# A change to a kernel

A Trainium2 kernel in Tile. Each change is traced through the code before it is run; then its result is given, and at the end why.

## The inputs

From the reference program:

~~~python
D_MODEL = 1024
BATCH = 1
SEQ = 512
DEPTH = 1
DEC_BATCH = 1
DEC_SEQ = 2048
PAST_LEN = 128
POOL_WINDOWS = (2, 4, 8, 16)
POOL_GROUPS = len(POOL_WINDOWS)
POOL_WIDTH = D_MODEL // 2
POOL_GROUP_DIM = POOL_WIDTH // POOL_GROUPS
N_HEADS = 8
QK_NOPE_DIM = 64
QK_ROPE_DIM = 32
QK_HEAD_DIM = QK_NOPE_DIM + QK_ROPE_DIM
V_HEAD_DIM = 64
Q_LORA_RANK = 256
KV_LORA_RANK = 128
ATTN_WIDTH = N_HEADS * V_HEAD_DIM
MIX_WIDTH = POOL_WIDTH + ATTN_WIDTH
IN_PROJ_WIDTH = POOL_WIDTH + Q_LORA_RANK + KV_LORA_RANK + QK_ROPE_DIM
Q_BLOCK = 128
ROPE_THETA = 10000.0
D_FF = 2816
CONV_WIDTH = 3
EPS = 1e-6
kernel_name = 'hymba_pool_mla_convffn_encoder'
_drawn_inputs = setup_inputs
def setup_inputs(seed: int = 0) -> dict:
    key = jax.random.key(seed)
    ks = jax.random.split(key, 20)
    f32 = jnp.float32
    def normal(k, shape, scale):
        return jax.random.normal(k, shape, f32) * scale
    def gain(k, shape):
        return 1.0 + 0.02 * jax.random.normal(k, shape, f32)
    return {
        'x_prompt': normal(ks[0], (BATCH, SEQ, D_MODEL), 1.0),
        'x_sample': normal(ks[1], (DEC_BATCH, DEC_SEQ, D_MODEL), 1.0),
        'norm_mix_g': gain(ks[2], (DEPTH, D_MODEL)),
        'w_in': normal(ks[3], (DEPTH, D_MODEL, IN_PROJ_WIDTH), D_MODEL ** -0.5),
        'q_norm_g': gain(ks[4], (DEPTH, Q_LORA_RANK)),
        'w_uq': normal(ks[5], (DEPTH, Q_LORA_RANK, N_HEADS * QK_HEAD_DIM), Q_LORA_RANK ** -0.5),
        'kv_norm_g': gain(ks[6], (DEPTH, KV_LORA_RANK)),
        'w_ukv': normal(ks[7], (DEPTH, KV_LORA_RANK, N_HEADS * (QK_NOPE_DIM + V_HEAD_DIM)), KV_LORA_RANK ** -0.5),
        'w_pool': normal(ks[8], (DEPTH, POOL_GROUPS, POOL_GROUP_DIM, POOL_GROUP_DIM), POOL_GROUP_DIM ** -0.5),
        'pool_scale': gain(ks[9], (DEPTH, POOL_WIDTH)),
        'w_out': normal(ks[10], (DEPTH, MIX_WIDTH, D_MODEL), MIX_WIDTH ** -0.5),
        'norm_ffn_g': gain(ks[11], (DEPTH, D_MODEL)),
        'w_up': normal(ks[12], (DEPTH, D_MODEL, 2 * D_FF), D_MODEL ** -0.5),
        'conv_w': normal(ks[13], (DEPTH, CONV_WIDTH, 2 * D_FF), CONV_WIDTH ** -0.5),
        'conv_b': normal(ks[14], (DEPTH, 2 * D_FF), 0.02),
        'w_down': normal(ks[15], (DEPTH, D_FF, D_MODEL), D_FF ** -0.5),
        'final_norm_g': gain(ks[16], (D_MODEL,)),
    }
def setup_inputs(seed=0):
    import zlib
    import numpy as np
    out = dict(_drawn_inputs(seed))
    spreads = {}
    factors = {'norm_mix_g': 4.712,
     'q_norm_g': 8.0,
     'kv_norm_g': 8.0,
     'pool_scale': 4.962,
     'norm_ffn_g': 13.149,
     'conv_b': 13.503,
     'final_norm_g': 8.164}
    for name, (base, spread) in spreads.items():
        noise = np.random.default_rng([zlib.crc32(name.encode()), seed]).standard_normal(out[name].shape)
        drawn = base * np.exp(spread * noise) if base else spread * noise
        out[name] = jnp.asarray(drawn.astype(out[name].dtype))
    for name, factor in factors.items():
        out[name] = (out[name] * factor).astype(out[name].dtype)
    return out
~~~

## The kernel

This version passes the check below. Parts that the changes do not touch are left out, as marked.

~~~python
import math
from contextlib import ExitStack
import numpy as np
import concourse.bass as bass
import concourse.tile as tile
from concourse import bass_isa, mybir
from concourse.masks import make_identity
from concourse._compat import with_exitstack
F16 = mybir.dt.float16
F32 = mybir.dt.float32
F32R = mybir.dt.float32r
I32 = mybir.dt.int32
AF = mybir.ActivationFunctionType
ALU = mybir.AluOpType
AX = mybir.AxisListType
PSUM = bass.MemoryType.PSUM
DRAM = bass.MemoryType.DRAM
P = 128
D = 1024
KT = D // P
POOL_W = 512
# ... lines 22 to 35 left out
LN_SHIFT = math.log(2.0 ** 14)
SCORE_SCALE = 1.0 / math.sqrt(QKD)
VW = 130
# ... lines 39 to 41 left out
def encoder(ctx, tc, ins, outs, seq_names=("x_prompt", "x_sample")):
# ... lines 43 to 46 left out
    for name, out in zip(seq_names, outs):
        s = ins[name].shape[1]
        seqs.append(dict(x=ins[name][0], y=out[0], S=s, base=base, name=name))
        base += s
    NTOK = base
    DFF = ins["w_down"].shape[1]
    NF = DFF // P
    cpool = ctx.enter_context(tc.tile_pool(name="const", bufs=1))
    dram = ctx.enter_context(tc.tile_pool(name="dram", bufs=1, space=DRAM))
    def tp(name, bufs, side="left", **kw):
        return tc.tile_pool(name=name, bufs=bufs, side=side, reuse_waits="tile", **kw)
    def small(shape, name, dt=F32, p=cpool, **kw):
        return p.tile(shape, dt, name=name, **kw)
    ident = small([P, P], "ident")
# ... lines 61 to 69 stand in the diff
        n_scale[0] += 1
        i = n_scale[0]
        if p is cpool:
            tags = [f"p2c{i}", f"p2s{i}", f"p2i{i}"]
        else:
            tags = ["p2c", f"p2s{n}", f"p2i{n}"]
        c = p.tile([P, n], F32, name=f"p2c{i}", tag=tags[0], bufs=bufs)
        s = p.tile([P, n], F32, name=f"p2s{i}", tag=tags[1], bufs=bufs)
        inv = p.tile([P, n], F32, name=f"p2i{i}", tag=tags[2], bufs=bufs)
        dve.tensor_scalar(out=c, in0=m, scalar1=1e-30, scalar2=1e30, op0=ALU.max, op1=ALU.min)
        dve.tensor_scalar(out=c.bitcast(I32), in0=c.bitcast(I32), scalar1=0x7F800000, scalar2=None,
                          op0=ALU.bitwise_and)
        dve.tensor_scalar(out=inv, in0=c, scalar1=pow2(1 - k), scalar2=None, op0=ALU.mult)
        dve.reciprocal(s, inv)
# ... lines 84 to 91 left out
    def recip(name, a, k=1.0, p=cpool):
        o = p.tile(list(a.shape), F32, name=name)
        if k != 1.0:
            dve.tensor_scalar(out=o, in0=a, scalar1=1.0 / k, scalar2=None, op0=ALU.mult)
            dve.reciprocal(o, o)
        else:
            dve.reciprocal(o, a)
        return o
    def split(hi, lo, src, scale=1.0):
        splits((hi, lo, src, scale))
    def splits(*parts):
        for hi, _, src, scale in parts:
            if isinstance(scale, float):
                act.activation(hi, src, AF.Copy, scale=scale)
            else:
                act.activation(hi, src, AF.Identity, scale=scale)
        for hi, lo, src, scale in parts:
            if isinstance(scale, float) and scale == 1.0:
                dve.tensor_tensor(out=lo, in0=src, in1=hi, op=ALU.subtract)
            else:
                dve.scalar_tensor_tensor(out=lo, in0=src, scalar=scale, in1=hi, op0=ALU.mult, op1=ALU.subtract)
    def scale_in_place(src, scale):
        dve.tensor_scalar(out=src, in0=src, scalar1=scale, scalar2=None, op0=ALU.mult)
    def split_by_pool(hi, lo, src, scale):
        if scale is not None:
            scale_in_place(src, scale)
        act.activation(hi, src, AF.Copy)
        pool.tensor_tensor(out=lo, in0=src, in1=hi, op=ALU.subtract)
    def rsqrt_steps(p, t, name):
        n = t.shape[-1]
        r = p.tile([P, n], F32, name=f"r_{name}", tag=f"rs_r{n}")
        pool.tensor_tensor(out=r, in0=t, in1=neg_half[:, :n], op=ALU.pow)
        yield r
# ... lines 125 to 128 left out
        yield r
# ... lines 130 to 154 left out
    def load_head(s, h):
        S = s["S"]
        i = 0 if s is seqs[0] else 1
# ... lines 158 to 167 left out
    gT = small([P, 23], "gT")
    ctab = small([P, 4, 2 * NF], "ctab")
    chunks = []
    for s in seqs:
        n = s["S"] // CT
        for c in range(n):
            chunks.append(dict(s=s, c=c, a0=c * CT, last=c == n - 1, id=f"{s['name'][2]}{c}"))
    NC = len(chunks)
    with tp("wA", 1) as wA, tp("pA", 2) as pA, tc.manual_schedule():
# ... lines 177 to 182 left out
        gs = small([P, 19], "gs")
        edge = wA.tile([P, 4, 2 * HALO], F32, name="edge")
        def load_x(k):
# ... lines 186 to 189 left out
            ch["xt"] = pA.tile([P, NT, D], F32, name=f"x_{ch['id']}", tag="xt")
# ... lines 191 to 198 left out
        def norm_sq(p, src, name, xn, steps=None):
            ssq = p.tile([P, NT], F32, name=f"ssq_{name}", tag="ssq")
            for t in range(NT):
                if steps:
                    next(steps)
                if xn is src:
# ... lines 205 to 207 left out
                act.activation(junk, src[:, t, :], AF.Square, accum_out=ssq[:, t:t + 1])
# ... lines 209 to 212 left out
        def norm_steps(p, src, name, xn, ssq, by_act=False):
            dve.tensor_scalar(out=ssq, in0=ssq, scalar1=1.0 / D, scalar2=EPS, op0=ALU.mult, op1=ALU.add)
            steps = rsqrt_steps(p, ssq, name)
            yield next(steps)
            r = next(steps)
            if by_act:
                dve.tensor_scalar(out=r, in0=r, scalar1=1024.0, scalar2=None, op0=ALU.mult)
                for t in range(NT):
                    act.activation(xn[:, t, :], src[:, t, :], AF.Identity, scale=r[:, t:t + 1])
# ... lines 222 to 227 left out
        def norm_T(ps, xn, hT, name, kp, g0):
            tpt = ps.tile([P, 2, CT], F32, name=f"tp_{name}{kp}", tag="mm" if ps is psM else "tp")
            for j in range(2):
                k = 2 * kp + j
                for t in range(NT):
                    pe.transpose(tpt[:, j, t * P:(t + 1) * P], xn[:, t, k * P:(k + 1) * P], ident)
# ... lines 234 to 240 left out
        raw = rawS_cm.enter_context(tp("rawS", 1, "right"))
# ... lines 242 to 245 left out
        w_uq_r = raw.tile([P, 2, H * QKD], F32, name="w_uq_r")
        w_ukv_r = raw.tile([P, H, 2, 64], F32, name="w_ukv_r")
        w_pl_r = raw.tile([P, 4, P], F32, name="w_pl_r")
        grow = raw.tile([23, P], F32, name="grow")
        crow = raw.tile([2 * NF, 4, P], F32, name="crow")
        am = raw.tile([P, 16], F32, name="am")
        amp = raw.tile([P, 8], F32, name="amp")
        amr = small([P, 16], "amr")
# ... lines 254 to 275 left out
        def amax(col, src, axis=AX.X, dst=None):
            d = am if dst is None else dst
            dve.tensor_reduce(d[:, col:col + 1], src, axis=axis, op=ALU.max, apply_absolute_value=True)
        def all_max(a, b):
            pool.partition_all_reduce(amr[:, a:b], am[:, a:b], channels=P, reduce_op=bass_isa.ReduceOp.max)
        gps = psL.tile([P, LATW], F32, name="gps", tag="lat")
        pe.transpose(gps[:, :23], grow, ident[:23, :23])
# ... lines 283 to 289 left out
        def w_lat_max(k):
            amax(k, w_lat_r[:, 2 * k:2 * k + 2, :], AX.XY, dst=amp)
# ... lines 292 to 316 left out
        def splits_lat():
            for kp in range(4):
# ... lines 319 to 321 left out
                if kp in (2, 3):
                    yield
# ... lines 324 to 329 left out
        amax(4, w_up_r[:, 0:2, :], AX.XY, dst=amp)
        for _ in rows:
            pass
        amax(5, w_up_r[:, 2:4, :], AX.XY, dst=amp)
        rawL_cm.close()
        def lat(k, ts, hook=None):
# ... lines 336 to 341 left out
            for t in ts:
# ... lines 343 to 346 left out
                ch["lps"].append(lp)
# ... lines 348 to 354 left out
            for t in ts:
                lp = ch["lps"][t]
                for j, (c0, c1) in enumerate(((0, QL), (QL, QL + KVL))):
                    junk = pA.tile([P, D], F32, name=f"junkl_{ch['id']}{t}{j}", tag="junk", bufs=1)
                    act.activation(junk[:, c0:c1], lp[:, c0:c1], AF.Square,
# ... lines 360 to 362 left out
        def lat_norm(k):
# ... lines 364 to 370 left out
            for t in range(NT):
                lp = ch["lps"][t]
                act.activation(latn[:, t, 0:QL], lp[:, 0:QL], AF.Identity, scale=r2[:, 2 * t:2 * t + 1])
                act.activation(latn[:, t, QL:QL + KVL], lp[:, QL:QL + KVL], AF.Identity,
                               scale=r2[:, 2 * t + 1:2 * t + 2])
# ... lines 376 to 384 left out
            pool.tensor_tensor(out=krr[:, :, 0:16], in0=krr[:, :, 0:16], in1=kt_[:, :, 0:16], op=ALU.subtract)
            pool.tensor_tensor(out=krr[:, :, 16:32], in0=krr[:, :, 16:32], in1=kt_[:, :, 16:32], op=ALU.add)
            ch["krr"] = krr
        def split_up(a, b):
            for k in range(a, b):
                hi, lo = (w_in_s[:, k, i, 0:POOL_W] for i in range(2))
                if k % 2:
                    split_by_pool(hi, lo, w_up_r[:, k, :], None)
                else:
                    split(hi, lo, w_up_r[:, k, :], swu[:, 0:1])
# ... lines 395 to 398 left out
        for k in range(2, 4):
            amax(4 + k, w_up_r[:, 2 * k:2 * k + 2, :], AX.XY, dst=amp)
# ... lines 401 to 408 left out
        for k in range(4):
            pe.transpose(cps[:, k, :], crow[:, k, :], ident[:2 * NF, :2 * NF])
# ... lines 411 to 415 left out
        uzc = small([P, NT, 2], "uzc")
        uzo = small([P, NT, 2], "uzo")
# ... lines 418 to 427 left out
        def upool(k, m):
# ... lines 429 to 442 left out
            if j == 1:
                act.activation(u[:, 2 * mp:2 * mp + 2, HALO:HALO + CT], ups, AF.Copy, scale=pow2(-21))
        def lat_T(k, part):
            ch = chunks[k]
            id_, latn, s, a0 = ch["id"], ch["latn"], ch["s"], ch["a0"]
            if part == 0:
                ch["lT"] = pA2.tile([P, 3, 2, CT], F16, name=f"lT_{id_}", tag="lT", bufs=2)
            lT = ch["lT"]
            t_ = psA.tile([P, 2, CT], F32, name=f"tl_{id_}{part}", tag="tp")
            if part == 0:
                for j in range(2):
                    for t in range(NT):
                        pe.transpose(t_[:, j, t * P:(t + 1) * P], latn[:, t, j * P:(j + 1) * P], ident)
# ... lines 456 to 458 left out
            for t in range(NT):
                pe.transpose(t_[:, 0, t * P:(t + 1) * P], latn[:, t, QL:QL + KVL], ident)
                pe.transpose(t_[:RD, 1, t * P:(t + 1) * P], ch["krr"][:, t, :], ident)
# ... lines 462 to 464 left out
        def keys_values(k, part):
            ch = chunks[k]
            id_, lT, s, a0 = ch["id"], ch["lT"], ch["s"], ch["a0"]
            if part == 0:
# ... lines 469 to 485 left out
        def queries(k):
# ... lines 487 to 503 left out
            dve.tensor_tensor(out=qa, in0=qps, in1=ch["rc"][:, 0:1, :].to_broadcast([P, 2, CT]), op=ALU.mult)
# ... lines 505 to 514 left out
        def pool_sums(k, u, eng):
            ch = chunks[k]
            c, last, id_ = ch["c"], ch["last"], ch["id"]
            W = CT + 2 * HALO
            bufs_ = [pA2.tile([P, 4, W], F32, name=f"s{id_}_{j}", tag=f"s{j}", bufs=1) for j in range(2)]
            cur, lo, hi = u, 0, W
            for lev in range(4):
                nxt = bufs_[lev % 2]
                if lev == 0:
                    lo += 1
                    x, y = cur[:, lev:, lo - 1:hi - 1], cur[:, lev:, lo:hi]
                else:
                    d = 2 ** (lev - 1)
                    lo, hi = lo + d, hi - d
                    x, y = cur[:, lev:, lo - d:hi - d], cur[:, lev:, lo + d:hi + d]
                eng.tensor_tensor(out=nxt[:, lev:, lo:hi], in0=x, in1=y, op=ALU.add)
                cur = nxt
                yield
            mid = slice(HALO, HALO + CT)
            es = []
            for cond, a, e in ((c == 0, 0, 0), (last, CT - HALO, HALO)):
                if cond:
                    for j in range(2):
# ... lines 538 to 540 left out
                        es.append((j, a, tmp))
            for g, w in enumerate(WINDOWS):
                sm = bufs_[g % 2][:, g, mid]
                dve.scalar_tensor_tensor(out=sm, in0=sm, scalar=1.0 / w, in1=u[:, g, mid],
                                         op0=ALU.mult, op1=ALU.subtract)
                yield
            for j, a, tmp in es:
                dve.tensor_tensor(out=bufs_[j][:, j::2, HALO + a:2 * HALO + a], in0=tmp,
                                  in1=u[:, j::2, HALO + a:2 * HALO + a], op=ALU.subtract)
            pls = pA2.tile([P, 2, 4, CT], F16, name=f"pls_{id_}", tag="pls", bufs=1)
            ch["pls"] = pls
            for j in range(2):
                split(pls[:, 0, j::2, :], pls[:, 1, j::2, :], bufs_[j][:, j::2, mid])
                yield
# ... lines 555 to 566 left out
        def halo(k):
# ... lines 568 to 571 left out
            else:
# ... lines 573 to 575 left out
                to_sum.append(k - 1)
            if ch["last"]:
                dve.memset(u[:, :, CT + HALO:CT + 2 * HALO], 0.0)
                to_sum.append(k)
        to_sum, to_mix = [], []
        cur_sum = [None]
        def sums(n=99):
            for _ in range(n):
                if cur_sum[0] is None:
# ... lines 585 to 589 left out
                if next(g, 1) == 1:
                    cur_sum[0] = None
                    to_mix.append(x)
# ... lines 593 to 599 left out
        amax(6, w_ukv_r[:, :, 0, :], AX.XY)
        amax(7, w_ukv_r[:, :, 1, :], AX.XY)
        amax(8, uq_v[:, :, :, 0:ND], AX.XYZ)
        amax(9, uq_v[:, :, :, ND:QKD], AX.XYZ)
        amax(10, w_pl_r, AX.XY)
# ... lines 605 to 611 left out
        qm = small([P, 1], "qm")
# ... lines 613 to 623 left out
        def split_uq(k):
            src = uq_v[:, k]
            hi, lo = (w_uq_s[:, k, i, :] for i in range(2))
            split(v(hi, 0, 512, ND), v(lo, 0, 512, ND), src[:, :, 0:ND], swq[:, 0:1])
            splits(*((v(hi, c, c + P, HR), v(lo, c, c + P, HR), src[:, :, r:r + HR], swqb[:, 0:1])
# ... lines 629 to 665 left out
        cs = recip("cs", qk_f, SCORE_SCALE)
        iswp = recip("iswp", swp)
        rho = small([P, 4], "rho")
# ... lines 669 to 717 left out
        lat_T(k, 1)
        keys_values(k - 1, 1)
        sums(4)
        sums()
        keys_values(k, 0)
        keys_values(k, 1)
        queries(k)
        mix()
        psA_cm.close()
    wC = out_ctx.enter_context(tp("wC", 1))
    w_o = wC.tile([P, 9, D], F32, name="w_o")
    iswo = wC.tile([P, 1], F32, name="iswo")
# ... lines 730 to 736 stand in the diff
            nc.sync.dma_start(w_o[:, m + 1, :], wo[:, m, :])
            yield
        for m in range(8):
            f = rho[:, m:m + 1] if m < 4 else ikv[:, 0:1]
            dve.tensor_copy(f2[:, m:m + 1], f)
            yield
            for hf in range(2):
                dve.tensor_reduce(am2[:, 2 * m + hf:2 * m + hf + 1], w_o[:, m + 1, hf * 512:hf * 512 + 512], axis=AX.X,
                                  op=ALU.max, apply_absolute_value=True)
                yield
            am_ = am2[:, 2 * m:2 * m + 2]
# ... lines 748 to 756 stand in the diff
        yield
        for m in range(2):
            yield from split_w_out(m, 4)
    def split_w_out(m, n=2):
        w = D // n
        for j in range(n):
            c = slice(j * w, j * w + w)
            split(w_o_part(m, 0)[:, c], w_o_part(m, 1)[:, c], w_o[:, m + 1, c], f2[:, m:m + 1])
            yield
    pCa = out_ctx.enter_context(tp("pCa", 2))
    psS_cm = ExitStack()
    psS = psS_cm.enter_context(tp("psS", 6, space=PSUM))
# ... lines 769 to 777 left out
    def c_oT(k, mp, n=2, ps=None):
# ... lines 779 to 785 left out
        if ps is None:
            ps = psY.tile([P, 2, CT], F32, name=f"tpo_{id_}{mp}", tag="tp")
        m0 = mp * n
        for j in range(n):
            for t in range(NT):
                pe.transpose(ps[:, j, t * P:(t + 1) * P], ch["ot"][:, t, (m0 + j) * P:(m0 + j + 1) * P], ident)
        split(mat[:, 0, m0:m0 + n, :], mat[:, 1, m0:m0 + n, :], ps)
    def c_mm(ch, t, nn, m, ps):
        for i, (a, b) in enumerate(THREE):
            pe.matmul(ps, ch["mpt" if m < 4 else "mat"][:, a, m % 4, t * P:(t + 1) * P],
                      w_o_part(m, b)[:, nn * 512:(nn + 1) * 512],
                      start=m == 0 and i == 0, stop=m == 7 and i == 2)
    with tp("pB", 2) as pB, tp("psX", 1, "right", space=PSUM) as psX, \
         tp("psT", 1, "right", space=PSUM) as psT, tc.manual_schedule():
        kq[1] = pB
        ones_f = pB.tile([P, 256], F32, name="ones_f", tag="mr2")
        dve.memset(ones_f, 1.0)
        ones2 = pB.tile([P, P], F32R, name="ones2", bufs=1)
# ... lines 804 to 809 stand in the diff
            nkt = S // P
            nq = min(2, nkt) if nkt <= 4 else 1
            w = nq * P
            assert nkt * w <= 2048
            n = 512 // w
            banks = [(t, min(t + n, nkt)) for t in range(0, nkt, n)]
            ne = min(3, len(banks))
            for h in range(H):
                for q0 in range(0, S, w):
                    units.append(dict(s=s, h=h, q0=q0, nq=nq, w=w, nkt=nkt, banks=banks, early=range(ne),
                                      late=range(ne, len(banks)), first=q0 == 0, st={}))
        heads = [(s, h) for s in seqs for h in range(H)]
        state = {}
        nbank = [0]
        def bank(name):
            nbank[0] += 1
            return (psS if nbank[0] % 7 else psT).tile([P, 512], F32, name=name, tag="st")
        def st_scores(i, b):
            u = units[i]
            s, h, w = u["s"], u["h"], u["w"]
            if u["first"] and b == 0:
                j = [x for x in range(len(heads)) if heads[x][0] is s and heads[x][1] == h][0]
# ... lines 832 to 834 left out
            st = u["st"][b] = bank(f"st_{i}_{b}")
            t0, t1 = u["banks"][b]
            for t in range(t0, t1):
                for n, (x, y) in enumerate(THREE):
                    pe.matmul(st[:, (t - t0) * w:(t - t0 + 1) * w], kt[:, x, t * P:(t + 1) * P],
                              qt[:, y, u["q0"]:u["q0"] + w], start=n == 0 and t == t0, stop=n == 2,
                              skip_group_check=True)
        def st_max(i, b):
            u = units[i]
            w = u["w"]
            t0, t1 = u["banks"][b]
            st = u["st"][b]
            if t1 - t0 == 4:
                if b == 0:
                    u["mx3"] = pB.tile([P, P, 3], F32, name=f"mx3_{i}", tag="mx3")
                if b == 3:
                    u["mx2"] = pB.tile([P, P], F32, name=f"mx2_{i}", tag="mx2")
                dve.tensor_reduce(u["mx2"] if b == 3 else u["mx3"][:, :, b], st.rearrange("p (t q) -> p q t", q=w),
                                  axis=AX.X, op=ALU.max)
            elif b:
                for t in range(2):
                    dve.tensor_tensor(out=u["mx"][:, :w], in0=st[:, t * w:(t + 1) * w], in1=u["mx"][:, :w], op=ALU.max)
            else:
                u["mx"] = pB.tile([P, 256], F32, name=f"mx_{i}", tag="mx")
                dve.tensor_reduce(u["mx"][:, :w], st[:, :(t1 - t0) * w].rearrange("p (t q) -> p q t", q=w), axis=AX.X,
                                  op=ALU.max)
        def st_fold(i):
            u = units[i]
# ... lines 863 to 883 stand in the diff
            nq = u["nq"]
            mc = pB.tile([P, 2], F32, name=f"mc_{i}", tag="mc")
            m = mc[:, 0:nq]
            dve.tensor_reduce(m, u["xp"].rearrange("p (j k) -> p j k", j=nq), axis=AX.X, op=ALU.max)
            hi, lo = p3[:, 0:nq, :, 0], p3[:, 0:nq, :, 1]
            mb = m.rearrange("p (j o) -> p j o", o=1).to_broadcast([P, nq, 4])
# ... lines 890 to 905 stand in the diff
            w = u["w"]
            t0, t1 = u["banks"][b]
            n = t1 - t0
            r = slice(32 * b, 32 * b + 2)
            pe.matmul(u["st"][b][:, :n * w].rearrange("p (t q) -> p t q", q=w), ones2[r, :],
                      u["mr"][r, :w].rearrange("p (o q) -> p o q", o=1).to_broadcast([2, n, w]), start=False,
                      stop=True, skip_group_check=True, tile_position=(32 * b, 0))
        def cols(u, b):
            t0, t1 = u["banks"][b]
            return slice(t0 * u["w"], t1 * u["w"])
        def st_exp(i, b):
            u = units[i]
# ... lines 918 to 934 stand in the diff
        def st_lo(i, b):
            u = units[i]
            c = cols(u, b)
            pool.tensor_tensor(out=u["pl"][:, c], in0=u["pf"][:, c], in1=u["ph"][:, c], op=ALU.subtract)
        def st_pv(i, part):
# ... lines 940 to 946 stand in the diff
            jobs = [(j, t) for j in range(nq) for t in range(nkt)]
            n = len(jobs)
            parts = PARTS
            for j, t in jobs[parts[part] * n // 16:parts[part + 1] * n // 16]:
                c0 = t * w + j * P
                pe.matmul(op[:, j, 0:129], u["ph"][:, c0:c0 + P], V[:, k0 + t, h, 0:129], start=t == 0, stop=False)
                pe.matmul(op[:, j, 64:129], u["pl"][:, c0:c0 + P], V[:, k0 + t, h, 64:129], start=False,
                          stop=t == nkt - 1)
        def st_out(i):
            u = units[i]
            s, h, nq, op = u["s"], u["h"], u["nq"], u["op"]
            qi = u["q0"] // P
            grp = qi // 4
            key = ("t", s["base"], h, grp)
            if key not in state:
                state[key] = pB.tile([P, 4, VW], F32, name=f"t_{i}", tag="tacc")
            tt = state[key]
            act.activation(tt[:, qi % 4:qi % 4 + nq, 0:129], op[:, 0:nq, 0:129], AF.Copy)
            if (qi + nq) % 4 == 0 or (qi + nq) * P == s["S"]:
                n = qi % 4 + nq
                pool.tensor_tensor(out=tt[:, :n, 64:128], in0=tt[:, :n, 64:128], in1=tt[:, :n, 0:64], op=ALU.add)
        def st_out2(i):
            u = units[i]
            s, h, nq = u["s"], u["h"], u["nq"]
            qi = u["q0"] // P
            grp = qi // 4
            tt = state["t", s["base"], h, grp]
            if (qi + nq) % 4 == 0 or (qi + nq) * P == s["S"]:
                n = qi % 4 + nq
                ri = pB.tile([P, 4], F32, name=f"ri_{i}", tag="ri")
                dve.reciprocal(ri[:, :n], tt[:, :n, 128])
                okey = ("o", s["base"], h // 2, grp)
                if h % 2 == 0:
                    state[okey] = pB.tile([P, 4, P], F32, name=f"o_{i}", tag="opair", bufs=5)
                ot = state[okey]
                b0 = (h % 2) * 64
                dve.tensor_tensor(out=ot[:, :n, b0:b0 + 64], in0=tt[:, :n, 64:128],
                                   in1=ri[:, :n].rearrange("p (n o) -> p n o", o=1).to_broadcast([P, n, 64]), op=ALU.mult)
                if h % 2 == 1:
                    r0 = grp * 512
# ... lines 987 to 995 stand in the diff
                if (t, nn) not in ps_first:
                    ps_first[t, nn] = psS.tile([P, 512], F32, name=f"ps_C0{t}{nn}", tag="st")
                c_mm(chunks[0], t, nn, m, ps_first[t, nn])
        def run(fn, k, *a):
            if 0 <= k < NU:
                fn(k, *a)
        def some(fn, k, bs):
            if 0 <= k < NU:
                for b in bs:
                    if b < len(units[k]["banks"]):
                        fn(k, b)
# ... lines 1007 to 1029 stand in the diff
            l3=lambda i: some(st_lo, i, [3]),
# ... lines 1031 to 1043 stand in the diff
            for x in order.split():
                step[x](i)
            if i >= NU // 4 and i % 4 in (0, 1):
                next(prep, None)
            if i == NU - 8:
                for _ in prep:
                    pass
# ... lines 1051 to 1072 stand in the diff
    ups, downs = [x[0] for x in blocks], [x[1] for x in blocks]
    CMAX = 512
    BMAX = max(sum(n for _, _, n in b) for b in downs)
    NCH = max(len(b) for b in ups + downs)
    NTM = CMAX // P
    PIECES = [(p0, min(8, NF - p0)) for p0 in range(0, NF, 8)]
    w_up = ins["w_up"][0].rearrange("(k p) f -> p k f", p=P)
    w_dn = ins["w_down"][0].rearrange("(f p) d -> p f d", p=P)
    ffn_ctx = ExitStack()
    pW = ffn_ctx.enter_context(tp("pW", 3, "right"))
    pE = ffn_ctx.enter_context(tp("pE", 2, "right"))
    pH = ffn_ctx.enter_context(tp("pH", NCH, "right"))
# ... lines 1085 to 1096 left out
    def load_h2(bi, ci):
# ... lines 1098 to 1107 left out
        h2.append((t.rearrange("p (k r) t -> p k r t", r=2)[:, :, :, a - a0:hi - a0], hi - a, a == 0, last))
# ... lines 1109 to 1113 left out
    def load_up(bi, f):
        raws = []
        for side in range(2):
            col = f + side * NF
            wr = pW.tile([P, KT, P], F32, name=f"wr_{bi}_{f}_{side}", tag="wr")
            nc.sync.dma_start(wr, w_up[:, :, col * P:(col + 1) * P])
            raws.append(wr)
# ... lines 1121 to 1123 left out
    def prep_up(bi, f, raws, ws):
        if bi == 0:
            am = pE.tile([P, 2], F32, name=f"wam_{f}", tag="wam")
            for side, wr in enumerate(raws):
                dve.tensor_reduce(am[:, side:side + 1], wr, axis=AX.XY, op=ALU.max, apply_absolute_value=True)
            ar = pE.tile([P, 2], F32, name=f"war_{f}", tag="war")
            pool.partition_all_reduce(ar, am, channels=P, reduce_op=bass_isa.ReduceOp.max)
            yield
            sc, inv = pow2_scale(ar, 15, p=pE)
            dve.tensor_copy(sF2[:, :, f], sc)
            for side in range(2):
                c = cw2[:, :, side, f:f + 1]
                dve.tensor_scalar(out=c, in0=c, scalar1=inv[:, side:side + 1], scalar2=None, op0=ALU.mult)
        for side, wr in enumerate(raws):
            col = f + side * NF
            w = pW.tile([P, KT, 2, P], F16, name=f"ws_{bi}_{f}_{side}", tag="ws", bufs=4)
            split(w[:, :, 0, :], w[:, :, 1, :], wr, sF[:, col:col + 1])
            ws.append(w)
            yield
    def up_chunk(bi, f, ci, ws, h2, gm, hook=None):
# ... lines 1144 to 1146 left out
        for side in range(2):
            col = f + side * NF
            ps = psU_[0].tile([P, 512], F32, name=f"up_{bi}_{f}_{ci}_{side}", tag="u")
            m = 0
            for k in range(KT):
                if hook and (side, k) == (0, 2):
                    hook()
                for x, y in THREE:
                    pe.matmul(ps[:, :ncol], ws[side][:, k, x, :], ht[:, k, y, :ncol],
                              start=m == 0, stop=m == 3 * KT - 1)
                    m += 1
            c = pE.tile([P, CMAX], F32, name=f"c_{bi}_{f}_{ci}_{side}", tag=f"c{side}",
                        bufs=2 if side == 0 else NCH + 1)
            act.activation(c[:, :n], ps[:, :n], AF.Identity, scale=cw[:, 1, col:col + 1], bias=ctab[:, 3, col:col + 1])
# ... lines 1161 to 1171 left out
            cc.append(c)
# ... lines 1173 to 1175 left out
        dve.tensor_reduce(gm[:, ci:ci + 1], gf[:, :n], axis=AX.X, op=ALU.max, apply_absolute_value=True)
        return gf
    def up_scale(bi, f, gm):
        gmx = pE.tile([P, 1], F32, name=f"gmx_{bi}_{f}", tag="gmx")
        dve.tensor_reduce(gmx, gm[:, :len(ups[bi])], axis=AX.X, op=ALU.max)
# ... lines 1181 to 1191 left out
    def g_scale(bi, nm, f0, f1, rr):
        imx = pE.tile([P, 1], F32, name=f"imx{nm}_{bi}", tag="imx")
        dve.tensor_reduce(imx, invG[:, f0:f1], axis=AX.X, op=ALU.max)
        imr = pE.tile([P, 1], F32, name=f"imr{nm}_{bi}", tag=f"imr{nm}")
        pool.partition_all_reduce(imr, imx, channels=P, reduce_op=bass_isa.ReduceOp.max)
        sM = pE.tile([P, 1], F32, name=f"sM{nm}_{bi}", tag="sM")
        dve.reciprocal(sM, imr)
        dve.tensor_scalar(out=rr[:, f0:f1], in0=invG[:, f0:f1], scalar1=sM[:, 0:1], scalar2=None, op0=ALU.mult)
        return imr
    def load_down(bi, d):
        raws = []
        for pi, (p0, pn) in enumerate(PIECES):
            wr = pW.tile([P, 8, P], F32, name=f"wd_{bi}_{d}_{pi}", tag="wr")
            nc.sync.dma_start(wr[:, :pn, :], w_dn[:, p0:p0 + pn, d * P:(d + 1) * P])
            raws.append(wr)
        return raws
    def max_down(d, raws):
        am = pE.tile([P, 4], F32, name=f"dam_{d}", tag="dam")
        for pi, (p0, pn) in enumerate(PIECES):
            dve.tensor_reduce(am[:, pi:pi + 1], raws[pi][:, :pn, :], axis=AX.XY, op=ALU.max, apply_absolute_value=True)
        am1 = pE.tile([P, 1], F32, name=f"dam1_{d}", tag="dam1")
        dve.tensor_reduce(am1, am[:, :len(PIECES)], axis=AX.X, op=ALU.max)
        ar = pE.tile([P, 1], F32, name=f"dar_{d}", tag="dar")
        pool.partition_all_reduce(ar, am1, channels=P, reduce_op=bass_isa.ReduceOp.max)
# ... lines 1216 to 1220 left out
    def split_down(bi, d, raws, rr, f0, f1, out):
        if f0 >= f1:
            return
        fs = pE.tile([P, NF], F32, name=f"fs_{bi}_{d}_{f0}", tag="fs")
        dve.tensor_scalar(out=fs[:, f0:f1], in0=rr[:, f0:f1], scalar1=sD[:, d:d + 1], scalar2=None, op0=ALU.mult)
        for f in range(f0, f1):
            pi, fi = divmod(f, 8)
            if fi == 0:
                out.append(pW.tile([P, 8, 2, P], F16, name=f"wds_{bi}_{d}_{pi}", tag="ws", bufs=4))
            w = out[pi]
            split(w[:, fi, 0, :], w[:, fi, 1, :], raws[pi][:, fi, :], fs[:, f:f + 1])
    def down_mm(bi, d, ci, w, f0, f1, acc, hooks=()):
        s, a, n = downs[bi][ci]
        o = sum(x[2] for x in downs[bi][:ci])
        for f in range(f0, f1):
            part = int(f == NF - 1)
            if f in (0, NF - 1):
                acc[part] = psU_[0].tile([P, 512], F32, name=f"dn{part}_{bi}_{d}_{ci}", tag="u")
            if f in hooks:
                run_post()
            for x, y in THREE:
                pe.matmul(acc[part][:, :n], w[f // 8][:, f % 8, x, :], G_[0][:, f, y, o:o + n],
                          start=f in (0, NF - 1) and (x, y) == (0, 0), stop=f >= NF - 2 and (x, y) == (1, 0))
    def down_sum(bi, d, ci, acc, ysc):
        n = downs[bi][ci][2]
        yt = pE.tile([P, CMAX], F32, name=f"yt_{bi}_{d}_{ci}", tag="c0")
        act.activation(yt[:, :n], acc[0][:, :n], AF.Identity, scale=ysc[0][:, 0:1])
# ... lines 1248 to 1250 left out
    def down_post(bi, d, ci, yt, ys, ssq):
        nt = downs[bi][ci][2] // P
        yp = psY.tile([P, 4, P], F32, name=f"yp_{bi}_{d}_{ci}", tag="tp")
        for t in range(nt):
            pe.transpose(yp[:, t, :], yt[:, t * P:(t + 1) * P], ident)
        dst = ys[ci][:, :nt, d * P:(d + 1) * P]
        dve.tensor_tensor(out=dst, in0=yp[:, :nt, :], in1=dst, op=ALU.add)
        for t in range(nt):
            act.activation(yp[:, t, :], ys[ci][:, t, d * P:(d + 1) * P], AF.Square, accum_out=ssq[ci][:, t, d:d + 1])
# ... lines 1260 to 1263 left out
    def gained(y, d, eng):
        g = fng[:, d * P:(d + 1) * P].rearrange("p (o c) -> p o c", o=1).to_broadcast([P, y.shape[1], P])
        eng.tensor_tensor(out=y, in0=y, in1=g, op=ALU.mult)
# ... lines 1267 to 1273 left out
    def final_norm(bi, ci, ys, ssq):
# ... lines 1275 to 1278 left out
        dve.tensor_reduce(sq[:, :nt], ssq[ci][:, :nt, :], axis=AX.X, op=ALU.add)
# ... lines 1280 to 1282 left out
        parts = 2 if end else 1
        w = D // parts
        for t in range(nt):
            for j in range(parts):
                c = slice(j * w, j * w + w)
                y = ys[ci][:, t, c]
                if t % 2:
                    act.activation(y, y, AF.Identity, scale=r[:, t:t + 1])
# ... lines 1291 to 1294 left out
    with tp("pC", 2) as pC, tc.manual_schedule():
        dve.tensor_scalar(out=i2, in0=sg2, scalar1=1024.0, scalar2=None, op0=ALU.mult)
        dve.reciprocal(i2, i2)
# ... lines 1298 to 1307 left out
        def c_add(ch, t, ps):
            xt = ch["xt"]
            for nn in range(2):
                c = slice(nn * 512, (nn + 1) * 512)
                dve.scalar_tensor_tensor(out=xt[:, t, c], in0=ps[t, nn], scalar=iswo[:, 0:1], in1=xt[:, t, c],
                                         op0=ALU.mult, op1=ALU.add)
        def c_norm(k):
# ... lines 1315 to 1324 left out
            for t in range(NT):
# ... lines 1326 to 1328 left out
                act.activation(rows[:, t, :, 0, :], x, AF.Copy)
                pool.tensor_tensor(out=rows[:, t, :, 1, :], in0=x, in1=rows[:, t, :, 0, :], op=ALU.subtract)
                nc.sync.dma_start(s["h2"][a0 + t * P:a0 + (t + 1) * P, :], rows[:, t].rearrange("p k r c -> p (k r c)"))
        gB = pC.tile([P, D], F32, name="gB", bufs=1)
        nc.scalar.dma_start(gB, ins["norm_ffn_g"].to_broadcast([P, D]))
        c_load(0)
        c_load(1)
        for k in range(NC):
# ... lines 1337 to 1347 left out
            else:
                pss = {(t, nn): psS.tile([P, 512], F32, name=f"ps_C{k}{t}{nn}", tag="st")
# ... lines 1350 to 1352 left out
                for t in range(NT):
                    for nn in range(2):
                        for m in range(8):
                            if m % 4 == 0:
# ... lines 1357 to 1359 left out
                                if k == NC - 2 and sl == 2:
                                    prep = prep_up(0, 0, raws, nxt)
                                if k == NC - 2 and sl % 2 == 0:
                                    next(prep, None)
# ... lines 1364 to 1379 left out
    with tp("pG", 1) as pG, tc.manual_schedule():
        G_[0] = pG.tile([P, NF, 2, BMAX], F16, name="G")
        fng = pG.tile([P, D], F32, name="fng")
        nc.scalar.dma_start(fng, ins["final_norm_g"].rearrange("(o d) -> o d", o=1).to_broadcast([P, D]))
# ... lines 1384 to 1386 left out
        for bi, (up, dn) in enumerate(blocks):
            nb = len(up)
            rr = pE.tile([P, NF], F32, name=f"rr_{bi}", tag="rr")
            for f in range(NF):
# ... lines 1391 to 1399 left out
                prep = iter(()) if last else prep_up(bi, f + 1, raws, nxt)
                if gfs:
                    next(prep, None)
                for ci in range(len(gfs), nb):
                    gfs.append(up_chunk(bi, f, ci, ws, h2, gm, run_post))
                    if bi and f == 0 and ci == 0:
                        raws = load_up(bi, 1)
                        prep = prep_up(bi, 1, raws, nxt)
                        continue
                    if not last:
                        run_all(prep)
                        continue
                    if ci == 0:
                        imA = g_scale(bi, "A", 0, NF - 1, rr)
# ... lines 1414 to 1421 left out
                run_all(prep)
# ... lines 1423 to 1426 left out
            imB = g_scale(bi, "B", NF - 1, NF, rr)
# ... lines 1428 to 1433 left out
            for ci, (s, a, n) in enumerate(dn):
                t = pH.tile([P, NTM, D], F32, name=f"y_{bi}_{ci}", tag="hy")
                nc.sync.dma_start(t[:, :n // P, :], s["x1"][a:a + n, :].rearrange("(t p) d -> p t d", p=P))
                ys.append(t)
                ssq.append(pE.tile([P, NTM, KT], F32, name=f"ssq_{bi}_{ci}", tag=f"fssq{ci}", bufs=1))
            h2.clear()
            for d in range(KT):
                w, dws = dws, []
                ysc = []
                for nm, im in (("A", imA), ("B", imB)):
                    y_ = pE.tile([P, 1], F32, name=f"ysc{nm}_{bi}_{d}", tag=f"ysc{nm}")
                    dve.tensor_tensor(out=y_, in0=isD[:, d:d + 1], in1=im, op=ALU.mult)
                    ysc.append(y_)
# ... lines 1447 to 1449 left out
                elif bi + 1 < len(blocks):
                    raws = load_up(bi + 1, 0)
                    nxt = []
                    prep = prep_up(bi + 1, 0, raws, nxt)
                accs = [{} for _ in dn]
                for ci in range(nb):
                    if d == 0 and ci == 0 and nb > 1:
                        cuts = sorted({0, min(16, NF - 1), NF - 1, NF})
                        for f0, f1 in zip(cuts, cuts[1:]):
                            for cj in range(2):
                                if (f1, cj) != (NF, 1):
                                    down_mm(bi, d, cj, w, f0, f1, accs[cj])
# ... lines 1462 to 1471 left out
                    if not more and bi + 1 < len(blocks) and ci == min(1, nb - 1):
                        next(prep, None)
# ... lines 1474 to 1479 left out
                    if mids:
                        post.append((bi, d, ci, down_sum(bi, d, ci, accs[ci], ysc), ys, ssq))
                    if more and bi == 0 and ci == 0 and d > 0:
                        ar = max_down(d + 1, raws)
                    if not mids:
                        if more:
                            split_down(bi, d + 1, raws, rr, 8, min(16, NF), dws)
                        elif bi + 1 < len(blocks):
                            run_all(prep)
                        post.append((bi, d, ci, down_sum(bi, d, ci, accs[ci], ysc), ys, ssq))
# ... lines 1490 to 1493 left out
def ffn_blocks(seqs):
# ... lines 1495 to 1497 left out
    for runs in ([(b, 0, h), (a, 0, a["S"])], [(b, h, b["S"] - h)]):
        up, down = [], []
        for s, t, n in runs:
            end = t + n
            x = t
            while x < end:
                m = end - x if end - x <= 511 or (end == s["S"] and end - x == 512) else 511
                up.append((s, x, m))
                x += m
            down += [(s, x, min(512, end - x)) for x in range(t, end, 512)]
        blocks.append((up, down))
    return blocks
def shape_constants(S):
# ... lines 1511 to 1514 left out
    row = np.concatenate([cos, sin], axis=1).reshape(S // P, P, RD).transpose(1, 0, 2)
    col = np.stack([np.tile(cos.T, (H, 1)), np.tile(sin.T, (H, 1))], axis=1) * np.float32(2.0 ** -20)
# ... lines 1517 to 1541 left out
~~~

## The check

Each version is built for the chip and then run in the instruction-level simulator with its race detector on. The run must end, and the outputs must be finite and agree with the reference within bounds. A version can fail by a data race, a semaphore race, a deadlock, NaN or inf, wrong values, a read of memory that it has not written, or a refusal by the build. The simulator fills memory that was never written with NaN and refuses most reads of bytes that still belong to an earlier tile. Tile gives a tile its slot at its first write; tiles of one tag take their slots in the order in which the code first writes them, while other ready work may be reordered; a deadlock over slots is found when the kernel is built.

## Change 1, to the kernel above

~~~diff
--- before.py
+++ after.py
@@ -61,9 +61,7 @@
     make_identity(nc, ident)
     neg_half = small([P, 16], "neg_half")
     dve.memset(neg_half, -0.5)
-    ln_shift = small([P, 1], "ln_shift")
-    dve.memset(ln_shift, LN_SHIFT)
-    act.activation(small([P, 1], "warm"), ln_shift, AF.Square)
+    act.activation(small([P, 1], "warm"), neg_half[:, 0:1], AF.Square)
     n_scale = [0]
     def pow2_scale(m, k, p=cpool, bufs=None):
         n = m.shape[-1]
@@ -730,7 +728,7 @@
     f2 = wC.tile([P, 8], F32, name="f2")
     def w_o_part(m, part):
         return w_o[:, m, part * 512:part * 512 + 512].bitcast(F16)
-    def prep_w_out(raw):
+    def prep_w_out(raw, bank):
         am2 = raw.tile([P, 17], F32, name="am2", bufs=1)
         wo = ins["w_out"][0].rearrange("(k p) n -> p k n", p=P)
         for m in range(8):
@@ -748,9 +746,16 @@
             dve.tensor_scalar(out=am_, in0=am_, scalar1=f2[:, m:m + 1], scalar2=None, op0=ALU.mult)
         dve.tensor_reduce(am2[:, 16:17], am2[:, 0:16], axis=AX.X, op=ALU.max, apply_absolute_value=True)
         yield
+        pm = bank("pm")
+        pe.transpose(pm[0:1, 0:P], am2[:, 16:17], ident)
+        yield
+        m1 = raw.tile([1, 1], F32, name="m1", bufs=1)
+        dve.tensor_reduce(m1, pm[0:1, 0:P], axis=AX.X, op=ALU.max)
+        yield
+        pe.transpose(pm[:, 0:1], m1.to_broadcast([1, P]), ident[:1, :1])
+        yield
         amr2 = raw.tile([P, 1], F32, name="amr2", bufs=1)
-        pool.partition_all_reduce(amr2, am2[:, 16:17], channels=P, reduce_op=bass_isa.ReduceOp.max)
-        yield
+        dve.tensor_copy(amr2, pm[:, 0:1])
         swo, swo_i = pow2_scale(amr2, 15)
         dve.tensor_copy(iswo, swo_i)
         dve.tensor_scalar(out=f2, in0=f2, scalar1=swo[:, 0:1], scalar2=None, op0=ALU.mult)
@@ -804,6 +809,9 @@
         dve.tensor_copy(ones2, ones_f[:, 0:P])
         p3 = pB.tile([P, 2, 4, 32], F32, name="p3", bufs=1)
         dve.memset(p3, 0.0)
+        shift = pB.tile([P, 1], F32, name="shift", bufs=1)
+        dve.reciprocal(shift, cs)
+        dve.tensor_scalar(out=shift, in0=shift, scalar1=LN_SHIFT, scalar2=None, op0=ALU.mult)
         units = []
         for s in seqs:
             S = s["S"]
@@ -863,21 +871,15 @@
             if len(u["banks"]) == 4:
                 u["mx"] = pB.tile([P, 256], F32, name=f"mx_{i}", tag="mx")
                 dve.tensor_reduce(u["mx"][:, 0:P], u["mx3"], axis=AX.X, op=ALU.max)
-        def side_tile(i):
-            if ("x", i) not in state:
-                state["x", i] = psX.tile([P, 512], F32, name=f"x_{i}", tag="x")
-            return state["x", i]
         def st_T(i):
             u = units[i]
+            x = state["x", i] = psX.tile([P, 512], F32, name=f"x_{i}", tag="x")
             parts = [u["mx"][:, j * P:(j + 1) * P] for j in range(u["nq"])]
             if u["nq"] == 1:
-                if i > LAG and units[i - 1 - LAG]["nq"] > 1:
-                    dve.tensor_tensor(out=parts[0], in0=parts[0], in1=u["mx2"], op=ALU.max)
-                else:
-                    parts.append(u["mx2"])
-            xp = u["xp"] = side_tile(i - 1)[:, 512 - len(parts) * P:]
+                parts.append(u["mx2"])
+            u["xp"], u["mrp"] = x[:, 0:256], x[:, 512 - u["w"]:]
             for j, part in enumerate(parts):
-                pe.matmul(xp[:, j * P:(j + 1) * P], part, ident, is_transpose=True, start=True, stop=True,
+                pe.matmul(u["xp"][:, j * P:(j + 1) * P], part, ident, is_transpose=True, start=j == 0, stop=True,
                           skip_group_check=True)
         def st_redT(i):
             u = units[i]
@@ -890,16 +892,16 @@
             dve.tensor_scalar(out=hi.bitcast(I32), in0=mb.bitcast(I32), scalar1=-4096, scalar2=None,
                               op0=ALU.bitwise_and)
             for j in range(nq):
-                dve.tensor_scalar(out=lo[:, j], in0=mb[:, j], scalar1=p3[:, j, 0, 0:1], scalar2=None,
-                                  op0=ALU.subtract)
+                dve.tensor_scalar(out=lo[:, j], in0=mb[:, j], scalar1=p3[:, j, 0, 0:1], scalar2=shift[:, 0:1],
+                                  op0=ALU.subtract, op1=ALU.subtract)
         def st_rep(i):
             u = units[i]
             nq, w = u["nq"], u["w"]
             for j in range(nq):
-                pe.matmul(u["xp"][:, j * P:(j + 1) * P], p3[:, j].rearrange("p a b -> p (a b)"), ident,
-                          is_transpose=True, start=True, stop=True, skip_group_check=True)
+                pe.matmul(u["mrp"][:, j * P:(j + 1) * P], p3[:, j].rearrange("p a b -> p (a b)"), ident,
+                          is_transpose=True, start=False, stop=True, skip_group_check=True)
             mr = pB.tile([P, 256], F32R, name=f"mr2_{i}", tag="mr2")
-            act.activation(mr[:, :w], u["xp"][:, :w], AF.Copy, scale=-1.0)
+            act.activation(mr[:, :w], u["mrp"][:, :w], AF.Copy, scale=-1.0)
             u["mr"] = mr
         def st_r1(i, b):
             u = units[i]
@@ -918,17 +920,16 @@
             if b == 0:
                 u["pf"] = pB.tile([P, 2048], F32, name=f"pf_{i}", tag="pf")
             c = cols(u, b)
-            act.activation(u["pf"][:, c], u["st"][b][:, :c.stop - c.start], AF.Exp, bias=ln_shift[:, 0:1],
-                           scale=cs[:, 0:1])
-        def st_hi(i, b):
+            act.activation(u["pf"][:, c], u["st"][b][:, :c.stop - c.start], AF.Exp, scale=cs[:, 0:1])
+        def st_hi(i, b, n=1, eng=None):
             u = units[i]
             if "ph" not in u:
                 u["ph"] = pB.tile([P, 2048], F16, name=f"ph_{i}", tag="ph", bufs=3)
                 u["pl"] = pB.tile([P, 2048], F16, name=f"pl_{i}", tag="pl", bufs=3)
-            c = cols(u, b)
-            if len(u["banks"]) == 4:
-                c = slice(c.start, cols(u, b + 1).stop)
-            if b:
+            if b >= len(u["banks"]):
+                return
+            c = slice(cols(u, b).start, cols(u, b + n - 1).stop)
+            if eng is dve:
                 dve.tensor_copy(u["ph"][:, c], u["pf"][:, c])
             else:
                 act.activation(u["ph"][:, c], u["pf"][:, c], AF.Copy)
@@ -940,7 +941,7 @@
             u = units[i]
             s, h, nq, nkt, w = u["s"], u["h"], u["nq"], u["nkt"], u["w"]
             if part == 0:
-                op = side_tile(i + LAG) if units[min(i + LAG + 1, NU - 1)]["nq"] == 1 else bank(f"op_{i}")
+                op = state["x", i + 2] if i + 2 < NU and units[i + 2]["nq"] == 1 else bank(f"op_{i}")
                 u["op"] = op[:, :2 * 129].rearrange("p (j c) -> p j c", j=2)
             op = u["op"]
             k0 = s["base"] // P
@@ -987,9 +988,8 @@
                     nc.sync.dma_start(s["ma"][r0:r0 + n * P, (h // 2) * P:(h // 2 + 1) * P]
                                       .rearrange("(t p) c -> p t c", p=P), ot[:, :n, :])
         NU = len(units)
-        prep = prep_w_out(pB)
-        LAG = 2
-        PARTS = [0, 10, 16]
+        prep = prep_w_out(pB, bank)
+        PARTS = [0, 8, 16]
         ps_first = {}
         def c_mm2(t, m):
             for nn in range(2):
@@ -1007,23 +1007,26 @@
         step = dict(
             r=lambda i: some(st_r1, i, range(4)),
             e=lambda i: some(st_exp, i, range(4)),
-            A=lambda i: run(st_pv, i - LAG, 0),
-            P=lambda i: run(st_pv, i - LAG, 1),
+            e0=lambda i: some(st_exp, i, range(3)),
+            e1=lambda i: some(st_exp, i, [3]),
+            A=lambda i: run(st_pv, i - 1, 0),
+            B=lambda i: run(st_pv, i - 2, 1),
             L=lambda i: some(st_scores, i + 1, [3]),
             a=lambda i: some(st_scores, i + 2, [0]),
             b=lambda i: some(st_scores, i + 2, [1]),
             c=lambda i: some(st_scores, i + 2, [2]),
             t=lambda i: some(st_scores, i + 3, [0]),
             u=lambda i: some(st_scores, i + 3, [1]),
-            v=lambda i: some(st_max, i + 3, [0]),
-            w=lambda i: some(st_max, i + 3, [1]),
             M=lambda i: some(st_max, i + 1, [3]),
             x=lambda i: some(st_max, i + 2, [0]),
             y=lambda i: some(st_max, i + 2, [1]),
             z=lambda i: some(st_max, i + 2, [2]),
             F=lambda i: run(st_fold, i + 2),
-            h=lambda i: run(st_hi, i, 0),
-            f=lambda i: run(st_hi, i, len(units[i]["banks"]) // 2) if i >= 0 else None,
+            h0=lambda i: run(st_hi, i, 0),
+            h1=lambda i: run(st_hi, i, 1),
+            f1=lambda i: run(st_hi, i, 1, 1, dve),
+            f2=lambda i: run(st_hi, i, 2, 1, dve),
+            f3=lambda i: run(st_hi, i, 3, 1, dve),
             l0=lambda i: some(st_lo, i, [0]),
             l1=lambda i: some(st_lo, i, [1]),
             l2=lambda i: some(st_lo, i, [2]),
@@ -1031,13 +1034,13 @@
             T=lambda i: run(st_T, i + 1),
             d=lambda i: run(st_redT, i + 1),
             R=lambda i: run(st_rep, i + 1),
-            o=lambda i: run(st_out, i - LAG),
-            q=lambda i: run(st_out2, i - LAG - 1))
-        START = ["a b x y", "a b T d t x u y R", "r e T d t R x y u f l1 h l0",
-                 "r e T d t R x y u f l1 h l0", "r e T d A P R x y f l1 h l0 o q"]
-        ORDER2 = "r e A P o T d a b x R f l1 y h q l0 c z F"
-        TURN = "r e A L a P M x T d o b h f R y l0 l1 c z F q"
-        ORDER = "r e A L a P M x T d o b h R y l0 l1 c z F f l2 l3 q"
+            o=lambda i: run(st_out, i - 2),
+            q=lambda i: run(st_out2, i - 3))
+        START = ["a b x y", "a b T d t x u y R", "r e T d t R x y u f1 l1 h0 l0",
+                 "r e T d t R x y u f1 l1 h0 l0 A", "r e T d B o R x y f1 l1 h0 l0 A"]
+        ORDER2 = "r e B o T d a b x R f1 l1 y h0 A q l0 c z F"
+        TURN = "r e B o L a M x T d b h0 f1 R y l0 l1 A c z F q"
+        ORDER = "r e0 B L o e1 a M f2 T d b c h0 R h1 l2 l0 l1 A x y z F f3 l3 q"
         for i in range(-2, NU):
             now, then = (units[min(max(k, 0), NU - 1)]["nq"] for k in (i, i + 1))
             order = START[i + 2] if i + 2 < len(START) else ORDER if now == 1 else TURN if then == 1 else ORDER2
@@ -1051,22 +1054,21 @@
                 c_load_m(0)
                 c_load_m(1)
         todo = [(0, 0), (0, 1), (1, 0), (1, 1), (0, 2), (1, 2), (0, 3), (1, 3)]
-        for i in range(NU, NU + LAG):
-            for part in range(2):
-                run(st_pv, i - LAG, part)
-            run(st_out2, i - LAG - 1)
-            run(st_out, i - LAG)
-            m = i - NU
+        st_pv(NU - 2, 1)
+        st_pv(NU - 1, 0)
+        st_out(NU - 2)
+        st_pv(NU - 1, 1)
+        st_out(NU - 1)
+        for m in range(2):
             if m == 1:
                 for mp in range(2):
                     c_oT(0, mp, 2, psS.tile([P, 512], F32, name=f"tpo_C0{mp}", tag="st")
                          .rearrange("p (m t) -> p m t", m=2))
-            if m == LAG - 1:
                 st_out2(NU - 1)
             for x in range(3 * m + 2, 3 * m + 5):
                 list(split_w_out(x))
-            for t, m in todo[:4]:
-                c_mm2(t, m)
+            for t, k in todo[:4]:
+                c_mm2(t, k)
             del todo[:4]
     mix_ctx.close()
     blocks = ffn_blocks(seqs)
~~~

### Trace

1. The hunks, in order.
   - `ln_shift` goes; `warm` reads `neg_half[:, 0:1]`.
   - `prep_w_out(raw, bank)` replaces the Pool all-reduce with a PSUM tile `pm` from `bank` (tag `st`), two PE transposes, `m1` [1,1] and a copy to `amr2`.
   - `shift` [P,1] is added in pB.
   - `st_T` makes `x_{i}` itself (psX, one slot), with `xp` = columns 0:256 and `mrp` = the last w columns. `st_rep` writes `mrp` with `start=False`.
   - `lo` subtracts `shift`; Exp loses its bias.
   - `st_hi` takes a count and an engine.
   - `st_pv` puts `op` in `state["x", i + 2]` or in a bank.
   - The step table, the order strings and the tail change.

2. The shift. `shift` = LN_SHIFT/cs, written by DVE after `cs` exists. `hi + lo` = m − shift; `scale=-1.0` gives −m + shift, and r1 adds it to the scores. Exp(cs·(s − m + shift)) = exp(cs(s − m))·2^14, as before. Rounding of `lo` in F32R is common to all keys of one query, so the division by column 128 removes it. Both pointer scalars are fp32, so they share one dtype, which one Vector instruction requires. No later use of `ln_shift` is printed.

3. Could `mrp` accumulate on stale data? The first transpose of `st_T` has `start=j == 0`. The Trainium skill's PSUM page says such a write clears the bits of the whole 2 KiB bank on the quadrants it writes, here all four. Columns 128:256 and `mrp` (256:512 or 384:512) therefore have clear bits, and each `start=False` fp32 transpose overwrites.

4. Could `op` destroy `xp` or `mrp`? For nq=1, at trip k, ORDER has `T d ... R ... A`: T makes x(k+1), d reduces `xp`, R writes and reads `mrp` (384:512), then A runs `st_pv(k-1, 0)` into columns 0:258 of x(k+1). At trip k+1, `B` then `o` finish that op before `T` asks for x(k+2). With one slot, the release precedes the next first write in code order. TURN has the same T, d, R, A order.

5. Hi/lo coverage. In ORDER, f2 and f3 write banks 2 and 3 by DVE, and h0 and h1 write banks 0 and 1 by ScalarE. `l2 l0 l1` and `l3` each follow their hi. For two banks, h0 and f1 cover both. `ph` has three slots; at trip k units k, k−1 and k−2 use it, and B for k−2 comes before f2.

6. The tail. The loop's last q is `st_out2(NU-4)`; only NU−1 is called later. The last head has 16 units, so NU−3 and NU−2 have qi 13 and 14, where `(qi + nq) % 4` is 2 and 3 and nothing would be done. `st_out` and both halves of `st_pv` are called for NU−2 and NU−1, so no output is lost.

7. The `pm` operands. `am2[:, 16:17]` is written by the reduce before the transpose. The [128,1] input gives row 0 of `pm`, `m1` is its maximum, and the [1,128] broadcast with a 1×1 identity gives [128,1]. Only VectorE reads PSUM. The values come out right.

8. Is there a slot for `pm`? The `st` tiles have six slots in psS and one in psT: seven. Sequence 0 (S=512, w=256) gives 16 units of two banks; sequence 1 (S=2048, w=128) gives 128 units of four banks, so NU = 144.
   - Early trips: at i=1, units 1, 2 and 3 hold six; Exp frees two; t and u take two; op_0 makes seven. It fits.
   - TURN at 15 ends with unit 16's four and unit 17's three, seven again.
   - A middle ORDER trip k starts with unit k's four and unit k+1's banks 0–2: seven. e0 frees three (4), L takes one (5), e1 frees one (4), a, b, c take three (7). All seven are held at the end of each trip, until the next trip's `r` and `e0`.

9. When does `pm` ask? `next(prep, None)` runs from i=36 at i%4 in (0,1), after the order string. The generator yields 8 times for DMAs, 3 times for each of 8 values of m (24), and once after `am2[:, 16:17]`: 33. Call 34 therefore runs `bank("pm")` and its transpose. Call n=1 is at i=36 and n=2 at 37; call 34 is at 36 + 64 + 1 = 101, well before the drain at 136. Calls 35, 36 and 37 come at 104, 105 and 108.

10. The state at the end of trip 101: unit 102 holds four banks (three from trip 100, the fourth from L) and unit 103 holds three from a, b, c. None has been read by Exp, which is each tile's last reader. `pm` finds no free slot, in psS or psT.

11. What could free one? Exp of unit 102 in trip 102, after `r`, that is `st_r1(102, b)`: PE matmuls written after the transpose into `pm`. The block is under `tc.manual_schedule()`, and TensorE matmuls start in program order, only LDWEIGHTS being pulled ahead. The transpose waits for Exp, Exp waits for r1, and r1 stands behind the transpose.

12. Could it be escaped? If r1 of unit 102 were moved ahead as ready work, `pm` would obtain a slot. The same would be needed in each trip until 108: at trip 102, c would want an eighth slot while unit 103's four, unit 104's two and `pm` hold seven. The scheduler body is not printed; the hand-written order strings suggest that code order is kept inside this block. The former Pool all-reduce needed no slot, so this demand is new.

13. Weighing. The shift, the PSUM bits, the op placement and the tail close. The eighth `st` tile at trip 101 forms a cycle on PE whenever written order holds, found as the kernel is built. Remaining doubt lies only in possible reordering. Forecast: a deadlock over the `st` slots.

Verdict before the run: it deadlocks (chance of passing: 22 in 100).

### Result

The version deadlocked.

~~~text
DeadlockException: Deadlock detected!
Tile pm_16079 (needed by I-16080, InstMatmult from kernel.py::750) is waiting for a slot of tag 'st' of pool 'psS' (bufs=6); all of that tag's slots are held by st_102_0_15871, st_102_2_15909, st_102_3_15980, st_103_0_15996, st_103_1_16021, st_103_2_16034.
If the tiles on a line above must be live at the same time, raise bufs= for their tag or give some of them another tag.
  line 1541, in kernel: nc = build(arrays)
  line 1534, in build: with tile.TileContext(nc) as tc:
~~~

## Trying a fix

Steps 8 to 11 found this: `pm` asks `psS` for a slot, its six are held by units 102 and 103, and `st_102_1` is likely in `psT`. A repair must open and close `pm` between `e1` and `a`, outside the `nbank` rotation.

~~~diff
--- before.py
+++ after.py
@@ -729,5 +729,5 @@
     def w_o_part(m, part):
         return w_o[:, m, part * 512:part * 512 + 512].bitcast(F16)
-    def prep_w_out(raw, bank):
+    def prep_w_out(raw):
         am2 = raw.tile([P, 17], F32, name="am2", bufs=1)
         wo = ins["w_out"][0].rearrange("(k p) n -> p k n", p=P)
@@ -747,12 +747,9 @@
         dve.tensor_reduce(am2[:, 16:17], am2[:, 0:16], axis=AX.X, op=ALU.max, apply_absolute_value=True)
         yield
-        pm = bank("pm")
+        pm = psS.tile([P, 512], F32, name="pm", tag="st")
         pe.transpose(pm[0:1, 0:P], am2[:, 16:17], ident)
-        yield
         m1 = raw.tile([1, 1], F32, name="m1", bufs=1)
         dve.tensor_reduce(m1, pm[0:1, 0:P], axis=AX.X, op=ALU.max)
-        yield
         pe.transpose(pm[:, 0:1], m1.to_broadcast([1, P]), ident[:1, :1])
-        yield
         amr2 = raw.tile([P, 1], F32, name="amr2", bufs=1)
         dve.tensor_copy(amr2, pm[:, 0:1])
@@ -989,5 +986,5 @@
                                       .rearrange("(t p) c -> p t c", p=P), ot[:, :n, :])
         NU = len(units)
-        prep = prep_w_out(pB, bank)
+        prep = prep_w_out(pB)
         PARTS = [0, 8, 16]
         ps_first = {}
@@ -1047,6 +1044,6 @@
             for x in order.split():
                 step[x](i)
-            if i >= NU // 4 and i % 4 in (0, 1):
-                next(prep, None)
+                if x == "e1" and i >= NU // 4 and i % 4 in (0, 1):
+                    next(prep, None)
             if i == NU - 8:
                 for _ in prep:
~~~

After `e1` of trip 101 only the four banks of unit 102 are live, so `psS` has at least two free slots. Without its yields `pm` is released before `a`, and the `psT` rotation does not shift. Every trip from 36 on uses ORDER, so the 34th call still comes at 101, before the drain. The risk left is a numerical or race fault elsewhere in the change, which the deadlock hid; the trace found none. Chance of passing: 84 in 100.

The patched version passed the check.

The run confirms that the transposes through `pm` find a slot between `e1` and `a`, and that the later trips and the tail build and give right values; it was not run on a chip. The patch cures the fault and keeps the PE maximum. It gives up the spread of the `pm` section over several trips, and moves every in-loop `prep` call to mid-trip. None of the hunks was tested alone. The word "must" in the text before the patch is too strong: between `e0` and `L` only four `st` tiles are live as well, so by the same count `pm` could open and close there. The drain at `NU - 8` still follows the order string, so it is safe only while `prep` has already passed `pm`.

## Why change 1 failed

A tile waits for a slot of its tag, and a slot comes free only after its holder's last use. For at least one holder, that use must not depend on the waiting instruction, for example through data, through an instruction that is kept behind it on its engine, or through a tile of the tag that is first written after it. The rule comes from the message together with the code's order. Before the change, the Pool all-reduce wrote `amr2` in SBUF and asked for no `st` slot.

On a chip. The build stops while the instructions are being ordered, so no program exists and nothing reaches a chip.

The trace in hindsight. The forecast was right, by the real cause. Steps 8 to 11 decided it, and their counts hold when recounted.

Step 4 holds a false detail. It says that `st_pv(k-1, 0)` writes "into columns 0:258 of x(k+1)". With nq=1 only `op[:, 0, 0:129]` is written, columns 0:129; 258 is the width of the view. Its conclusion stands.

Step 12 rested on the scheduler body, which is not printed; the first run settles that no reordering rescued `pm`. The patched version shows no second fault behind the deadlock, which bears out the trace on the shift, the PSUM bits and the tail as far as the check reaches.

To carry over. When an added PSUM tile borrows a tag from a hand-ordered loop, count that tag's live slots at the exact trip and step where the tile is first written, and check whether the instructions that free one are written after it.
